# A change to a kernel

A Trainium2 kernel in raw Bass. Each change is traced through the code before it is run; then its result is given, and at the end why.

## The inputs

From the reference program:

~~~python
D_MODEL = 1024
BATCH = 1
SEQ = 2048
DEPTH = 1
DEC_BATCH = 8
DEC_SEQ = 8
PAST_LEN = 16384
PAGE_SIZE = 128
N_MIXERS = 2
SSM_WIDTH = D_MODEL // 2
SSM_GROUP = 16
SSM_GROUPS = SSM_WIDTH // SSM_GROUP
SSM_STATE = 64
SGU_WIDTH = D_MODEL
SGU_HEADS = 8
SGU_HEAD_DIM = SGU_WIDTH // SGU_HEADS
CHUNK = 128
N_EXPERT_GROUPS = 4
EXPERTS_PER_GROUP = 4
N_EXPERTS = N_EXPERT_GROUPS * EXPERTS_PER_GROUP
TOP_K = 2
D_EXPERT = D_MODEL // 4
EPS = 1e-6
kernel_name = "hybrid_s5_sgu_hmoe_step"
_drawn_inputs = setup_inputs
def setup_inputs(seed: int = 0) -> dict:
    key = jax.random.key(seed)
    ks = jax.random.split(key, 32)
    f32 = jnp.float32
    n = jnp.arange(SSM_STATE, dtype=f32)
    return {
        "x_prompt": _normal(ks[0], (BATCH, SEQ, D_MODEL), 1.0),
        "x_sample": _normal(ks[1], (DEC_BATCH, DEC_SEQ, D_MODEL), 1.0),
        "state_ssm_re": _normal(ks[2], (DEC_BATCH, SSM_GROUPS, SSM_STATE), 0.1),
        "state_ssm_im": _normal(ks[3], (DEC_BATCH, SSM_GROUPS, SSM_STATE), 0.1),
        "norm_mix": 1.0 + _normal(ks[4], (DEPTH, D_MODEL), 0.05),
        "norm_ffn": 1.0 + _normal(ks[5], (DEPTH, D_MODEL), 0.05),
        "norm_final": 1.0 + _normal(ks[6], (D_MODEL,), 0.05),
        "ssm_w_in": _normal(ks[7], (D_MODEL, SSM_WIDTH), D_MODEL ** -0.5),
        "ssm_lambda_re": -0.5 + _normal(ks[8], (SSM_GROUPS, SSM_STATE), 0.01),
        "ssm_lambda_im": math.pi * n[None, :] + _normal(ks[9], (SSM_GROUPS, SSM_STATE), 0.01),
        "ssm_log_step": jax.random.uniform(ks[10], (SSM_GROUPS,), f32, math.log(1e-3), math.log(1e-1)),
        "ssm_b_re": _normal(ks[11], (SSM_GROUPS, SSM_STATE, SSM_GROUP), (2 * SSM_GROUP) ** -0.5),
        "ssm_b_im": _normal(ks[12], (SSM_GROUPS, SSM_STATE, SSM_GROUP), (2 * SSM_GROUP) ** -0.5),
        "ssm_c_re": _normal(ks[13], (SSM_GROUPS, SSM_GROUP, SSM_STATE), (2 * SSM_STATE) ** -0.5),
        "ssm_c_im": _normal(ks[14], (SSM_GROUPS, SSM_GROUP, SSM_STATE), (2 * SSM_STATE) ** -0.5),
        "ssm_d": 1.0 + _normal(ks[15], (SSM_GROUPS, SSM_GROUP), 0.1),
        "ssm_w_out": _normal(ks[16], (SSM_WIDTH, 2 * D_MODEL), SSM_WIDTH ** -0.5),
        "sgu_w_in": _normal(ks[17], (D_MODEL, 2 * SGU_WIDTH), D_MODEL ** -0.5),
        "sgu_norm_g": 1.0 + _normal(ks[18], (SGU_WIDTH,), 0.05),
        "sgu_norm_b": _normal(ks[19], (SGU_WIDTH,), 0.02),
        "sgu_w_s": _normal(ks[20], (SGU_HEADS, CHUNK, CHUNK), CHUNK ** -0.5),
        "sgu_b_s": 1.0 + _normal(ks[21], (SGU_HEADS, CHUNK), 0.1),
        "sgu_w_out": _normal(ks[22], (SGU_WIDTH, D_MODEL), SGU_WIDTH ** -0.5),
        "moe_router_group": _normal(ks[23], (DEPTH, D_MODEL, N_EXPERT_GROUPS), D_MODEL ** -0.5),
        "moe_router_expert": _normal(ks[24], (DEPTH, D_MODEL, N_EXPERTS), D_MODEL ** -0.5),
        "moe_w_gate": _normal(ks[25], (DEPTH, N_EXPERTS, D_MODEL, D_EXPERT), D_MODEL ** -0.5),
        "moe_w_up": _normal(ks[26], (DEPTH, N_EXPERTS, D_MODEL, D_EXPERT), D_MODEL ** -0.5),
        "moe_w_down": _normal(ks[27], (DEPTH, N_EXPERTS, D_EXPERT, D_MODEL), D_EXPERT ** -0.5),
    }
def setup_inputs(seed=0):
    import zlib
    import numpy as np
    out = dict(_drawn_inputs(seed))
    spreads = {}
    factors = {}
    for name, (base, spread) in spreads.items():
        noise = np.random.default_rng([zlib.crc32(name.encode()), seed]).standard_normal(out[name].shape)
        drawn = base * np.exp(spread * noise) if base else spread * noise
        out[name] = jnp.asarray(drawn.astype(out[name].dtype))
    for name, factor in factors.items():
        out[name] = (out[name] * factor).astype(out[name].dtype)
    return out
~~~

## The kernel

This version passes the check below. Parts that the changes do not touch are left out, as marked.

~~~python
from contextlib import ExitStack
import concourse.bass as bass
from concourse import mybir
F32 = mybir.dt.float32
I32 = mybir.dt.int32
U32 = mybir.dt.uint32
F32R = mybir.dt.float32r
ALU = mybir.AluOpType
ACT = mybir.ActivationFunctionType
AX = mybir.AxisListType.X
ds = bass.ds
P = 128
D = 1024
SEQ, DECB, DECS = 2048, 8, 8
L = 8
NCH = DECB + SEQ // L
NP_CH = SEQ // L
NT = NCH * L
KD = D // P
W = 512
G, GC, ST = 32, 16, 64
PR = G // 2
CB = W // P
# ... lines 24 to 27 left out
DE = 256
SLOTS = (2 * NT + NE * (P - 1)) // P
EPS = 1e-6
INV_2PI = 0.15915494309189535
ROUND = 12582912.0
PI_HI, PI_MID, PI_LO = 6.28125, 0.0019350051879882812, 3.0199159819e-07
PI_IN = 3.1415925
RSQRT_SEED = 1597463007.0
EW = KD * 2 * DE + (DE // P) * D
CUTS, UP_CUTS = 3, 2
CW = EW // CUTS
PIECES = KD + 1
END = (4, 8, 9)
FULL = 2 * NT // P
GAP = 1024
C_EXP, C_AT, C_NEXT, C_COL = (i * SLOTS for i in range(4))
COLS, REC = NE * TT, 5
TOKEN, SUM_AT, OUT_AT, CW_, ROOT = range(REC)
BATCHES = ((0, 7), (7, 12), (12, 15), (15, TT))
ROUTE_A, POS_AT, ROUTE_B = (8, 13, 15), (10, 15), (10, 15)
# ... lines 48 to 53 stand in the diff
FILLS = 1 + 2 * (G // 4)
K_AT, TURN_AT, E_DVE = 11, 13, 5
RING = 8
AHEAD = 4
BIG = 65536.0
def hybrid_kernel(nc, x_rows, x_first, x_cols, s0, par, bc_in, d_in, gmix, gffn, gfin, w_in, w_out, w_route,
                  w_gu, w_dn, y_out, st_out):
    yD = nc.dram_tensor("y_by_block", (CB, P, 8, NCH), F32, kind="Internal").ap()
    x2D = nc.dram_tensor("x_mid", (NT, D), F32, kind="Internal").ap()
    sumD = nc.dram_tensor("x_sums", (NT, D), F32, kind="Internal").ap()
    tabD = nc.dram_tensor("records", (P * COLS, REC), F32, kind="Internal").ap()
    outer = ExitStack()
    with outer:
        scope = [outer]
        def sb(name, shape, dt=F32):
            return scope[0].enter_context(nc.sbuf_tensor(name, shape, dt))
        def sem(name):
            return outer.enter_context(nc.semaphore(name))
        def cut(ap, n):
            return ap[0:n]
        pbig = outer.enter_context(nc.psum_tensor("pbig", [P, 8, 512], F32))
# ... lines 75 to 91 left out
        U = sb("U", [P, G, NCH])
        FO = sb("FO", [P, 2, PR, DECB + 1])
        mix = ExitStack()
        scope[0] = mix
        E = sb("E", [P, 2, PR, L * GC])
        tabs = sb("tabs", [P, 2224])
        BC = tabs[:, 0:1024].rearrange("p (a r c) -> p a r c", a=4, c=GC)
        BB = tabs[:, 1024:1536].rearrange("p (a r c) -> p a r c", a=2, c=GC)
        PW = tabs[:, 1536:1968].rearrange("p (a l r) -> p a l r", a=3, r=PR)
        PH = tabs[:, 1968:2224].rearrange("p (a l r) -> p a l r", a=2, r=PR)
        WT = sb("WT", [P, 2, PR, NP_CH])
        CL = sb("CL", [P, 2, PR, (L + 1) * GC])
        PAR = sb("PAR", [P, 3, PR])
        s0_sb = sb("s0_sb", [P, 2, PR, DECB])
        d_sb = sb("d_sb", [P, G])
# ... lines 107 to 109 left out
        F0 = sb("F0", [P, 2, PR, DECB])
        asq = sb("asq", [P, TA])
        rin = sb("rin", [P, TA])
        epsc = sb("epsc", [P, 1])
        aonly = ExitStack()
        scope[0] = aonly
        w1L = sb("w1L", [P, KD, W], F32R)
        w1H = sb("w1H", [P, KD, W], F32R)
        xT = [sb(f"xT{b}", [P, KD, P]) for b in range(2)]
        xH = [sb(f"xH{b}", [P, KD, P], F32R) for b in range(2)]
        xL = [sb(f"xL{b}", [P, KD, P], F32R) for b in range(2)]
        us = sb("us", [P, G, L, GC])
        p1 = sb("p1", [P, (L + 1) * PR * GC // 2])
        Kp = sb("Kp", [P, 8, L * GC])
        kd = sb("kd", [P, 8, GC])
        w1 = U[:, :, :].rearrange("p g k -> p (g k)")[:, 0:KD * W].rearrange("p (k c) -> p k c", c=W)
        us8 = WT[0:DECB, :, :, :].rearrange("p a r k -> p (a r k)")[:, 0:L * W].rearrange("p (g j c) -> p g j c", j=L, c=GC)
        AN = Kp[:, :, :].rearrange("p g k -> p (g k)")[:, 0:5 * 9 * PR].rearrange("p (f l r) -> p f l r", f=5, l=9)
        wt_tmp = U[:, 24:G, DECB + HALF:NCH]
        bt8 = low[:, 2 * D:2 * D + 8 * GC].rearrange("p (r c) -> p r c", c=GC)
        bt = [p1[:, k * 8 * GC:(k + 1) * 8 * GC].rearrange("p (r c) -> p r c", c=GC) for k in range(4)]
        aonly.close()
        bonly = ExitStack()
# ... lines 133 to 141 stand in the diff
        cst = ExitStack()
        scope[0] = cst
        w2H, w2L = [None] * 4, [None] * 4
        w2H[2] = sb("w2H2", [P, CB, 512], F32R)
        ysH = [sb("ysH0", [P, CB, P], F32R)]
        ysL = [sb("ysL0", [P, CB, P], F32R)]
        ys = [sb("ys0", [P, CB, P])]
        logit = sb("logit", [P, TT, 20])
        late = sb("late", [P, 2, TT])
        eid = sb("eid", [P, 2, TT])
        place = sb("place", [P, 2, TT])
        high = sb("high", [P, 2, TT])
        tokf = sb("tokf", [P, TT])
        tokB = sb("tokB", [P, TT])
        desc = sb("desc", [P, 4])
        R1 = [sb(f"R1{i}", [P, TT]) for i in range(2)]
        ytail = sb("ytail", [P, 8, NCH])
        w2L[2] = sb("w2L2", [P, CB, 512], F32R)
        w2H[3] = sb("w2H3", [P, CB, 512], F32R)
        w2L[3] = sb("w2L3", [P, CB, 512], F32R)
# ... lines 162 to 168 left out
        xr = [U[:, 24:G, :].rearrange("p g k -> p (g k)")[:, b * D:(b + 1) * D] for b in range(2)]
# ... lines 170 to 198 left out
        WL = sb("WL", [P, 2 * EW], F32R)
        est = ExitStack()
        scope[0] = est
        xg = [sb(f"xg{r}", [P, D]) for r in range(RING)]
        xgH = [sb(f"xgH{b}", [P, KD, P], F32R) for b in range(2)]
        xgL = [sb(f"xgL{b}", [P, KD, P], F32R) for b in range(2)]
        sl = sb("sl", [P, DE])
        hh = [sb(f"hh{b}", [P, DE]) for b in range(2)]
        hTH = [sb(f"hTH{b}", [P, 2, P], F32R) for b in range(2)]
        hTL = [sb(f"hTL{b}", [P, 2, P], F32R) for b in range(2)]
        fo = [sb(f"fo{r}", [P, D]) for r in range(4)]
        ess = sb("ess", [P, 2])
        emean = sb("emean", [P, 2])
        eroot = sb("eroot", [P, 2])
        gap = sb("gap", [P, GAP])
        WH = sb("WH", [P, 2 * EW], F32R)
        WR = sb("WR", [P, EW])
        est.close()
        wst.close()
# ... lines 218 to 224 stand in the diff
            gat0 gat1 gat2 gat3 xgt_done xgt_evac xgt_lo gu_done h_done sl_done ht_done ht_evac hi_split lo_split dn_done dn_evac wts0 wts1 wts2
ag0 ag1 ag2 ag3 as0 as1 as2 as3 os0 os1 os2 os3 acc_sq mean_set root_set fo_done_e ht_hi""".split()
        S = {n: sem(n) for n in names}
        block = outer.enter_context(nc.Block())
        NC = 12
        def early(t, n=2):
            return isinstance(t, int) and t < n
        def used(eng, t):
            return eng.value_load(ctrl[0:1, ds(C_AT + t, 1)], min_val=0, max_val=EW) != SKIP
        def unused(eng, t):
            return eng.value_load(ctrl[0:1, ds(C_AT + t, 1)], min_val=0, max_val=EW) == SKIP
        class Chain:
            def __init__(self, eng, s):
                self.eng, self.s, self.n = eng, s, 0
            def go(self, ins):
                self.n += 1
                ins.then_inc(self.s, 1)
            def __call__(self, ins):
                self.go(ins)
                self.eng.wait_ge(self.s, self.n)
        def a_rows(t):
            return P if t else DECB * L
        @block.sync
        def _(sp):
            def x_load(t):
                b, rows = t % 2, a_rows(t)
                if t >= 2:
                    sp.wait_ge(S["xl_done"], t - 1)
                sp.dma_start(xT[b][:, :, 0:rows], x_cols[t][:, :, 0:rows]).then_inc(S[f"x_in{b}"], 16)
            def row_load(t):
# ... lines 255 to 259 left out
                else:
                    h, j = divmod(t - 1, L)
                    k = j * NCH + DECB + h * HALF
# ... lines 263 to 269 left out
            for dst_, src in ((BC[:, :, :, :], bc_in), (s0_sb[:, :, :, :], s0), (d_sb[:, :], d_in)):
# ... lines 271 to 276 left out
            for t in range(2, TA):
                x_load(t)
                row_load(t)
                if t == 2:
                    sp.wait_ge(S["us_done"], 1)
                    for j in range(L):
                        sp.dma_start(us8[:, :, j, :], us[j * DECB:(j + 1) * DECB, :, L - 1, :]).then_inc(S["us8_in"], 16)
            sp.wait_ge(S["um_done"], TA)
            sp.wait_ge(S["k_full"], G // 8)
            for n in range(G // 8):
                sp.wait_ge(S["t_zero"], n + 1)
# ... lines 288 to 290 left out
            sp.wait_ge(S["tr_done"], FILLS)
            sp.dma_start(w2[:, :, :], w_out).then_inc(S["wout_in"], 16)
            sp.wait_ge(S["sq_done"], TA)
            sp.dma_start(gl_b, gfin.partition_broadcast(P)).then_inc(S["gl_in"], 16)
            for cb in range(CB - 1):
                sp.wait_ge(S["gelu_done"], 8 * (cb + 1))
# ... lines 297 to 302 left out
            for q in range(4):
                sp.wait_ge(S["gelu_done"], 8 * cb + 2 * q + 2)
# ... lines 305 to 313 left out
            sp.wait_ge(S["fo_done"], 2 * PR)
            sp.dma_start(st_out, FO[:, :, :, :]).then_inc(S["st_stored"], 16)
# ... lines 316 to 341 left out
            table = tabD.rearrange("(p c) w -> p c w", p=P)
            sp.dma_start(tab[:, 0:1, :], table[:, 0:1, :]).then_inc(S["tab_first"], 16)
            sp.dma_start(tab[:, 1:COLS, :], table[:, 1:COLS, :]).then_inc(S["tab_ready"], 16)
# ... lines 345 to 352 left out
        def _(pool):
# ... lines 354 to 365 left out
            def cmul(ore, oim, are, aim, bre, bim, ta, tb):
                ch(pool.tensor_tensor(ta, are, bre, ALU.mult))
                ch(pool.tensor_tensor(ore, aim, bim, ALU.mult))
                ch(pool.tensor_tensor(ore, ta, ore, ALU.subtract))
# ... lines 370 to 379 left out
            for h in (slice(0, hp), slice(hp, PR)):
                cre, cim = over_d(BC[:, 2, :, :], h), over_d(BC[:, 3, :, :], h)
                wre, wimn = over_c(PW[:, 0, :, :], h), over_c(PW[:, 2, :, :], h)
                lre, lim = v4(CL[:, 0, h, :]), v4(CL[:, 1, h, :])
# ... lines 384 to 389 left out
                ch(pool.tensor_tensor(lim, ta, lim, ALU.subtract))
# ... lines 391 to 400 left out
            pool.wait_ge(S["tr_done"], 1)
            ch(pool.memset(WT[:, 0, :, 0:1], 1.0))
            ch(pool.memset(WT[:, 1, :, 0:1], 0.0))
            for l in range(8):
                n = 1 << l
                if n == NP_CH // 2:
                    pool.memset(p1[:, 0:1], 0.0).then_inc(S["wt_half"], 1)
                    pool.wait_ge(S["wt_half"], 1)
                h = slice(0, PR if n < NP_CH // 2 else hp)
                m = h.stop
                pre = PH[:, 0, l, h].unsqueeze(2).to_broadcast([P, m, n])
                pim = PH[:, 1, l, h].unsqueeze(2).to_broadcast([P, m, n])
                tl = p1[:, 0:m * n].rearrange("p (r k) -> p r k", k=n)
                cmul(WT[:, 0, h, n:2 * n], WT[:, 1, h, n:2 * n], WT[:, 0, h, 0:n], WT[:, 1, h, 0:n], pre, pim, tl, None)
            pre = PW[:, 0, L, :].unsqueeze(2).to_broadcast([P, PR, DECB])
            pim = PW[:, 1, L, :].unsqueeze(2).to_broadcast([P, PR, DECB])
            cmul(F0[:, 0, :, :], F0[:, 1, :, :], s0_sb[:, 0, :, :], s0_sb[:, 1, :, :], pre, pim,
                 p1[:, 0:PR * DECB].rearrange("p (r k) -> p r k", k=DECB), None)
            pool.memset(p1[:, 0:1], 0.0).then_inc(S["tabs_ready"], 1)
# ... lines 420 to 449 stand in the diff
                b, rows = t % 2, P if t < TF else LAST
                if part == 0:
                    if t == 0:
                        pool.wait_ge(S["y_in"], 16 * (CB - 1) * 8)
                        pool.wait_ge(S["v_done"], PR)
                    if t >= 2:
                        pool.wait_ge(S["ys_lo"], 2 * t - 2)
                    pool.tensor_copy(ys[b][:, 0:CB - 1, 0:rows], yflat[:, 0:CB - 1, t * P:t * P + rows]).then_inc(S["ys_done"], 1)
                else:
                    if t == 0:
                        pool.wait_ge(S["y_tail"], 16 * 8)
                    pool.tensor_copy(ys[b][:, CB - 1, 0:rows], ylast[:, t * P:t * P + rows]).then_inc(S["ys_done"], 1)
            c_copy(0, 0)
            pool.wait_ge(S["y_done"], G)
            pool.iota(desc[:, :], [[-1, 4]], base=4, channel_multiplier=0, allow_small_or_imprecise_dtypes=True).then_inc(S["consts"], 1)
            pool.iota(tokf[:, :], [[P, TT]], base=0, channel_multiplier=1, allow_small_or_imprecise_dtypes=True).then_inc(S["consts"], 1)
            pool.iota(tokB[:, :], [[P, TT]], base=int(BIG), channel_multiplier=1, allow_small_or_imprecise_dtypes=True).then_inc(S["consts"], 1)
            pool.iota(slotc[:, :], [[0, 1]], base=0, channel_multiplier=1, allow_small_or_imprecise_dtypes=True).then_inc(S["consts"], 1)
            def file_rows(t, batch):
# ... lines 469 to 474 left out
            for part in range(2):
                c_copy(1, part)
            ch(pool.memset(tab[:, :, :], 0.0))
            pool.iota(tab[:, :, SUM_AT:OUT_AT + 1].bitcast(U32), [[0, COLS], [0, 2]], base=int(BIG), channel_multiplier=0).then_inc(S["tab_set"], 1)
            for t in range(2, 15):
                for part in range(2):
                    c_copy(t, part)
# ... lines 482 to 484 left out
            for part in range(2):
                c_copy(15, part)
            for t in range(4, 7):
                file_rows(t, 0)
            for part in range(2):
                c_copy(16, part)
# ... lines 491 to 578 left out
        def _(act):
# ... lines 580 to 583 left out
            act.activation(sm[:, 4, :], sm[:, 1, :], ACT.Exp, scale=float(L)).then_inc(S["act_small"], 1)
            def x_hi(t):
                b, rows = t % 2, a_rows(t)
                act.wait_ge(S[f"x_in{b}"], 16 * (t // 2) + 16)
                if t >= 2:
                    act.wait_ge(S["um_done"], t - 1)
                act.activation(xH[b][:, :, 0:rows], xT[b][:, :, 0:rows], ACT.Copy).then_inc(S["xh_done"], 1)
            def x_root(t):
# ... lines 592 to 597 left out
                act.activation(rin[0:rows, t:t + 1], asq[0:rows, t:t + 1], ACT.Sqrt, scale=1.0 / D, bias=epsc[0:rows, :]).then_inc(S["std_done"], 1)
            def w1_hi(k):
                act.wait_ge(S[f"win{k}"], 16)
                act.activation(w1H[:, k, :], w1[:, k, :], ACT.Copy, scale=gm_sb[:, k:k + 1]).then_inc(S["w1_hi"], 1)
            def spread(q):
                act.wait_ge(S["tr_done"], q + 1)
                bank = pbig[:, 4 + q % 4, :]
                if q == 0:
                    act.wait_ge(S["w1_lo"], KD)
                    act.activation(U[:, :, 0:DECB], bank[:, 0:G * DECB].rearrange("p (g k) -> p g k", g=G), ACT.Copy).then_inc(S["ue_act"], 1)
                else:
                    h, f = divmod(q - 1, 8)
                    k = DECB + h * HALF
                    act.activation(U[:, 4 * f:4 * f + 4, k:k + HALF], bank.rearrange("p (g k) -> p g k", g=4), ACT.Copy).then_inc(S["ue_act"], 1)
            def k_out():
                act.wait_ge(S["k_done"], 1)
                for n in range(G // 8):
                    rows = slice(2 * n * GC, (2 * n + 1) * GC)
                    for h in range(2):
                        act.activation(Kp[rows, :, :].rearrange("c (r h) k -> c r h k", h=2)[:, :, h, :],
                                       pbig[rows, 6 + h, :].rearrange("p (g k) -> p g k", g=4), ACT.Copy).then_inc(S["k_evac"], 1)
            def turned(f):
                act.wait_ge(S["et_done"], f + 1)
                act.activation(E[:, :, 2 * f:2 * f + 2, :], pbig[:, 6 + f % 2, :].rearrange("p (a r m) -> p a r m", a=2, r=2), ACT.Copy).then_inc(S["et_evac"], 1)
# ... lines 622 to 634 left out
            for t in range(TA):
                if 1 <= t < TA - 1:
# ... lines 637 to 641 left out
                    for q in range(2, 9, 2):
                        spread(q)
                if t == K_AT:
                    k_out()
                if t >= TURN_AT:
                    turned(2 * (t - TURN_AT))
                    turned(2 * (t - TURN_AT) + 1)
            for q in range(10, FILLS, 2):
                spread(q)
            def b_gelu(r):
                for g in range(2):
                    act.wait_ge(S["y_done"], 2 * r + g + 1)
                    act.activation(U[:, 2 * r + g, :], pbig[:, 4 + 2 * (r % 2) + g, 0:NCH], ACT.Gelu_apprx_tanh).then_inc(S["gelu_done"], 1)
            def w2_hi(n):
                act.activation(w2H[n][:, :, :], w2[:, :, n * 512:(n + 1) * 512], ACT.Copy).then_inc(S["w2_hi"], 1)
            def c_y_hi(t, part):
                b, rows = t % 2, P if t < TF else LAST
                act.wait_ge(S["ys_done"], 2 * t + part + 1)
                if t >= 2 and part == 0:
# ... lines 661 to 668 stand in the diff
            b_gelu(PR - 2)
            act.wait_ge(S["turned_on"], 2 * PR)
            w2_hi(3)
            c_y_hi(0, 0)
            b_gelu(PR - 1)
            act.wait_ge(S["y_done"], G)
            w2_hi(0)
            w2_hi(1)
            def c_gate(t):
                rows = P if t < TF else LAST
                if t >= 1:
                    act.wait_ge(S["x2_done"], t)
                    act.wait_ge(S["ssq_done"], t)
                for n in range(2):
                    act.wait_ge(S["a_done"], 4 * t + 1 + n)
                    act.activation(sg[0:rows, n * 512:(n + 1) * 512], pbig[0:rows, 2 + n, :], ACT.Sigmoid).then_inc(S["sig_done"], 1)
            def c_square(t):
                b, rows = t % 2, P if t < TF else LAST
                act.wait_ge(S["x2_done"], t + 1)
                act.activation(sg[0:rows, :], x2[b][0:rows, :], ACT.Square, accum_out=ssq[0:rows, t:t + 1]).then_inc(S["ssq_done"], 1)
            def c_turned(t):
                rows = P if t < TF else LAST
                for n in range(2):
# ... lines 692 to 694 left out
                    act.activation(xnT[:, 4 * n:4 * n + 4, 0:rows],
                                   pbig[:, 4 + n, :].rearrange("p (a m) -> p a m", a=4)[:, :, 0:rows], ACT.Copy).then_inc(S["xt_evac"], 1)
            def c_routed(t):
# ... lines 698 to 700 left out
                act.activation(logit[0:rows, t, :], pbig[0:rows, 6, 0:20], ACT.Copy,
                               scale=rr[0:rows, t:t + 1]).then_inc(S["rl_evac"], 1)
# ... lines 703 to 708 left out
            def cut_hi(to, c):
                if c < UP_CUTS:
                    for k in range(4 * c, 4 * c + 4):
                        act.activation(WH[:, ds(to + k * 2 * DE, 2 * DE)], WR[:, k * 2 * DE:(k + 1) * 2 * DE], ACT.Copy,
                                       scale=gf_p[:, k:k + 1]).then_inc(S["hi_split"], 1)
                else:
                    act.activation(WH[:, ds(to + c * CW, CW)], WR[:, c * CW:(c + 1) * CW], ACT.Copy).then_inc(S["hi_split"], 1)
            c_y_hi(0, 1)
            for part in range(2):
                c_y_hi(1, part)
            for t in range(TT):
# ... lines 720 to 727 left out
                if t + 2 < TT:
                    for part in range(2):
                        c_y_hi(t + 2, part)
# ... lines 731 to 737 left out
            def e_x(s, b):
                if not early(s):
                    act.wait_ge(S["gu_done"], s - 1)
                for n in range(2):
                    act.wait_ge(S["xgt_done"], 2 * s + n + 1)
                    act.activation(xgH[b][:, 4 * n:4 * n + 4, :], pbig[:, 4 + n, :].rearrange("p (a m) -> p a m", a=4), ACT.Copy).then_inc(S["xgt_evac"], 1)
            def e_silu(s, b):
# ... lines 745 to 747 left out
                act.activation(sl[:, :], pbig[:, 6, 0:DE], ACT.Silu, scale=recs[:, s, ROOT:ROOT + 1]).then_inc(S["sl_done"], 1)
            def e_ht_hi(s, b):
# ... lines 750 to 752 left out
                act.activation(hTH[b][:, :, :], pbig[:, 7, 0:2 * P].rearrange("p (a m) -> p a m", a=2), ACT.Copy).then_inc(S["ht_hi"], 1)
# ... lines 754 to 813 left out
        def _(pe):
            def a_tile(t):
                b, rows = t % 2, a_rows(t)
                pe.wait_ge(S["xh_done"], t + 1)
                pe.wait_ge(S["xl_done"], t + 1)
                if t >= 3:
                    pe.wait_ge(S["us_done"], t - 2)
                for k in range(KD):
# ... lines 822 to 826 left out
                    mm = pe.matmul(out, xL[b][:, k, 0:rows], w1H[:, k, :], start=False, stop=(k == KD - 1))
                mm.then_inc(S["um_done"], 1)
            def a_spread(q):
# ... lines 830 to 834 left out
                if q == 0:
                    pe.wait_ge(S["us8_in"], 16 * L)
                    for g in range(G):
                        mm = pe.transpose(bank[:, g * DECB:(g + 1) * DECB], us8[:, g, :, :].rearrange("p j c -> p (j c)"), ident[0:DECB, 0:DECB])
                else:
# ... lines 840 to 842 left out
                    for n in range(4):
                        g = 4 * f + n
                        mm = pe.transpose(bank[:, n * P:(n + 1) * P], us[:, g, :, :].rearrange("p j c -> p (j c)"), ident[:, :])
                mm.then_inc(S["tr_done"], 1)
            def k_groups():
                pe.wait_ge(S["cl_ready"], 1)
                for q in range(4):
                    for a in range(2):
                        for n in range(G // 8):
                            for h in range(2):
                                r = 4 * n + q
                                mm = pe.matmul(pbig[2 * n * GC:(2 * n + 1) * GC, 6 + h, q * P:(q + 1) * P], BB[h * ST:(h + 1) * ST, a, r, :],
                                               CL[h * ST:(h + 1) * ST, a, r, 0:L * GC], start=(a == 0), stop=(a == 1))
                mm.then_inc(S["k_done"], 1)
            def e_spread(f):
                if f == 0:
                    pe.wait_ge(S["e_pool"], 1)
                    pe.wait_ge(S["e_dve"], 1)
                    pe.wait_ge(S["k_evac"], G // 4)
# ... lines 862 to 864 left out
                for a in range(2):
                    for r in range(2):
                        mm = pe.transpose(bank[:, (2 * a + r) * P:(2 * a + r + 1) * P], E[:, a, 2 * f + r, :], ident[:, :])
                mm.then_inc(S["et_done"], 1)
            pe.wait_ge(S["c_pool"], 1)
            for t in range(TA):
# ... lines 871 to 881 left out
            for q in range(9, FILLS):
                a_spread(q)
            def b_state(r):
                b = r % 2
                if r == 0:
                    pe.wait_ge(S["ue_act"], 5)
                    pe.wait_ge(S["et_evac"], PR // 2)
                if r % 2 == 0:
                    q = 9 + r // 2
                    pe.wait_ge(S["ue_dve" if q % 2 else "ue_act"], q // 2 + 1)
                if r >= 2:
                    pe.wait_ge(S["v_used"], r - 1)
                for a in range(2):
                    for g in range(2):
                        h = g * ST
                        mm = pe.matmul(pbig[h:h + ST, 2 * b + a, 0:NCH], E[:, a, r, h:h + ST], U[:, 2 * r + g, :], start=True, stop=True)
                mm.then_inc(S["v_done"], 1)
            def b_out(r):
                b = r % 2
                if r == 0:
                    pe.wait_ge(S["ue_act"], 9)
# ... lines 903 to 921 stand in the diff
                if r + 2 < PR:
                    b_state(r + 2)
                b_out(r)
            pe.wait_ge(S["v_used"], PR)
            def c_proj(t, ns, ks=range(CB)):
                b, rows = t % 2, P if t < TF else LAST
                for n in ns:
                    if n == 2 or t == 0:
                        pe.wait_ge(S["ys_lo"], 2 * t + 1)
                    if t == 0:
                        pe.wait_ge(S["w2_lo"], (2, 3, 0, 1).index(n) + 1)
                    else:
                        pe.wait_ge(S["sig_done" if n >= 2 else "x2_done"], 2 * t - 3 + n if n >= 2 else t)
                    for k in ks:
                        if k == CB - 1:
                            pe.wait_ge(S["ys_lo"], 2 * t + 2)
                        pe.matmul(pbig[0:rows, n, :], ysH[b][:, k, 0:rows], w2H[n][:, k, :], start=(k == 0), stop=False)
                        pe.matmul(pbig[0:rows, n, :], ysH[b][:, k, 0:rows], w2L[n][:, k, :], start=False, stop=False)
                        mm = pe.matmul(pbig[0:rows, n, :], ysL[b][:, k, 0:rows], w2H[n][:, k, :], start=False, stop=(k == CB - 1))
                    if k == CB - 1:
                        mm.then_inc(S["a_done"], 1)
            def c_turn(t):
                b, rows = t % 2, P if t < TF else LAST
                pe.wait_ge(S["x2_done"], t + 1)
                for n in range(2):
                    if t >= 1:
                        pe.wait_ge(S["xt_evac"], 2 * t - 1 + n)
                    for k in range(4):
                        mm = pe.transpose(pbig[:, 4 + n, k * P:k * P + rows], x2[b][0:rows, (4 * n + k) * P:(4 * n + k + 1) * P],
                                          ident[0:rows, 0:rows])
                    mm.then_inc(S["xt_done"], 1)
            def c_logit(t):
# ... lines 954 to 957 left out
                for k in range(KD):
                    mm = pe.matmul(pbig[0:rows, 6, 0:20], xnT[:, k, 0:rows], wr_sb[:, k, :], start=(k == 0), stop=(k == KD - 1))
                mm.then_inc(S["rl_done"], 1)
# ... lines 961 to 968 left out
            for t in range(TT):
                if t == 0:
                    c_proj(0, (2, 3, 0, 1), range(CB - 1))
                    c_proj(0, (2, 3, 0, 1), (CB - 1,))
                    pe.wait_ge(S["gelu_done"], G)
# ... lines 974 to 995 left out
            for c in range(4):
                mm = pe.matmul(pbig[0:1, 1, c * SLOTS:(c + 1) * SLOTS], words_f[:, c:c + 1], ident[:, 0:SLOTS], start=True, stop=True)
            mm.then_inc(S["words_done"], 1)
            pe.wait_ge(S["ctl_done"], 1)
            pe.nop().then_inc(S["dn_done"], 1)
            def e_turn(s, r):
                pe.wait_ge(S[f"gat{r % 4}"], 4 * (s - r % 4) + 16)
                for n in range(2):
# ... lines 1004 to 1006 left out
                    for k in range(4):
                        mm = pe.transpose(pbig[:, 4 + n, k * P:(k + 1) * P], xg[r][:, (4 * n + k) * P:(4 * n + k + 1) * P], ident[:, :])
                    mm.then_inc(S["xgt_done"], 1)
            def e_up(s, b, off, e):
# ... lines 1011 to 1020 left out
                for k in range(KD):
                    mm = pe.matmul(pbig[:, 6, :], xgL[b][:, k, :], WH[:, ds(off + k * 2 * DE, 2 * DE)], start=False, stop=(k == KD - 1))
                mm.then_inc(S["gu_done"], 1)
            def e_hturn(s, b):
# ... lines 1025 to 1027 left out
                for k in range(2):
                    mm = pe.transpose(pbig[:, 7, k * P:(k + 1) * P], hh[b][:, k * P:(k + 1) * P], ident[:, :])
                mm.then_inc(S["ht_done"], 1)
            def e_down(s, b, off, e):
# ... lines 1032 to 1036 left out
                for n in range(2):
                    for k in range(2):
# ... lines 1039 to 1041 left out
                        mm = pe.matmul(pbig[:, n, :], hTL[b][:, k, :], WH[:, w], start=False, stop=(k == 1))
                mm.then_inc(S["dn_done"], 1)
# ... lines 1044 to 1080 left out
        def _(dve):
# ... lines 1082 to 1095 left out
            ch(ts(n_, n_, ROUND, None, ALU.subtract))
# ... lines 1097 to 1101 left out
            def w1_lo(k):
                dve.wait_ge(S["w1_hi"], k + 1)
                stt(w1L[:, k, :], w1[:, k, :], gm_sb[:, k:k + 1], w1H[:, k, :].bitcast(F32), ALU.mult, ALU.subtract).then_inc(S["w1_lo"], 1)
            def x_lo(t):
                b, rows = t % 2, a_rows(t)
                dve.wait_ge(S["xh_done"], t + 1)
                tt(xL[b][:, :, 0:rows], xT[b][:, :, 0:rows], xH[b][:, :, 0:rows].bitcast(F32), ALU.subtract).then_inc(S["xl_done"], 1)
            def x_scale(t):
# ... lines 1110 to 1115 left out
                if t == L + 1:
                    for q in range(1, 9, 2):
                        spread(q)
                    dve.wait_ge(S["tr_done"], 9)
                dve.wait_ge(S["um_done"], t + 1)
                ts(us[0:rows, :, j, :], pbig[0:rows, t % 3, :].rearrange("p (g c) -> p g c", c=GC), rin[0:rows, t:t + 1], None, ALU.mult).then_inc(S["us_done"], 1)
            def spread(q):
                dve.wait_ge(S["tr_done"], q + 1)
                h, f = divmod(q - 1, 8)
                k = DECB + h * HALF
                dve.tensor_copy(U[:, 4 * f:4 * f + 4, k:k + HALF], pbig[:, 4 + q % 4, :].rearrange("p (g k) -> p g k", g=4)).then_inc(S["ue_dve"], 1)
            def cmul(ore, oim, are, aim, bre, bim, tmp):
# ... lines 1128 to 1132 left out
                ch.go(tt(ore, ta, tb, ALU.subtract))
# ... lines 1134 to 1158 left out
            def inputs_turned():
# ... lines 1160 to 1172 left out
                ch(tt(ci, q[0], q[1], ALU.subtract))
                ch(tt(ci, ci, den, ALU.mult))
                dve.wait_ge(S["bc_in"], 48)
                for h in range(2):
                    r = slice(8 * h, 8 * h + 8)
# ... lines 1178 to 1180 left out
            def e_table(j):
                bre, bim = BB[:, 0, :, :], BB[:, 1, :, :]
                for h in range(2):
                    r = slice(8 * h, 8 * h + 8)
# ... lines 1185 to 1189 left out
            def k_diagonal():
                for n in range(G // 8):
                    p = slice(2 * n * GC, (2 * n + 1) * GC)
# ... lines 1193 to 1195 left out
                    tt(Kp[p, :, 0:GC], Kp[p, :, 0:GC], kd[p, :, :], ALU.add).then_inc(S["k_full"], 1)
            def turn_table(part):
                n, h = NP_CH // 2, slice(8, PR)
# ... lines 1199 to 1202 left out
                if part == 0:
# ... lines 1204 to 1206 left out
                    ch(tt(ore, wt_tmp, ore, ALU.subtract))
# ... lines 1208 to 1211 left out
                    dve.memset(sm[:, 9, :], 0.0).then_inc(S["wt_rest"], 1)
            for t in range(TA):
                if 1 <= t < TA - 1:
                    x_lo(t + 1)
                if t == 0:
                    powers()
                if t == 1:
                    inputs_turned()
                if 3 <= t < 3 + E_DVE:
                    e_table(t - 3)
                if t == 2 + E_DVE:
                    dve.memset(sm[:, 9, :], 0.0).then_inc(S["e_dve"], 1)
                if t == K_AT + 1:
                    k_diagonal()
                if t in (TA - 2, TA - 1):
                    turn_table(t - TA + 2)
                x_scale(t)
            for q in range(9, FILLS, 2):
                spread(q)
# ... lines 1231 to 1264 stand in the diff
                k = slice(0, CB - 1) if part == 0 else slice(CB - 1, CB)
                tt(ysL[b][:, k, 0:rows], ys[b][:, k, 0:rows], ysH[b][:, k, 0:rows].bitcast(F32), ALU.subtract).then_inc(S["ys_lo"], 1)
            def w2_lo(n):
# ... lines 1268 to 1274 stand in the diff
            w2_lo(0)
            w2_lo(1)
            dve.wait_ge(S["rt_in"], 32)
            dve.wait_ge(S["y_done"], G)
            for k in range(KD):
                ts(wr_sb[:, k, :], wr_sb[:, k, :], gf_p[:, k:k + 1], None, ALU.mult).then_inc(S["wr_scaled"], 1)
            dve.memset(rr[:, :], 0.0).then_inc(S["rr_zero"], 1)
            dve.wait_ge(S["rr_zero"], 1)
            def c_mix(t):
                b, rows = t % 2, P if t < TF else LAST
                at = [0]
                def lk(ins):
                    at[0] += 1
                    ins.then_inc(S["dchc"], 1)
                    dve.wait_ge(S["dchc"], NC * t + at[0])
                dve.wait_ge(S[f"xr_in{b}"], 8 * (t - b) + 16)
                if t >= 2:
                    dve.wait_ge(S[f"x2_st{b}"], 16 * (t - b))
                    dve.wait_ge(S["xt_done"], 2 * t - 2)
# ... lines 1294 to 1316 left out
            def route_a(n):
                lo, hi = BATCHES[n]
                T_, B_, m = slice(lo, hi), slice(0, hi - lo), hi - lo
# ... lines 1320 to 1334 left out
                tt(R3[0][:, T_, :], logit[:, T_, 0:NG], peak[0][:, B_, 0:1].to_broadcast([P, m, 4]), ALU.subtract).then_inc(S["exp_in"], 1)
# ... lines 1336 to 1338 left out
                dch.go(tt(gap5[:, B_, :], mx2, mx1, ALU.subtract))
# ... lines 1340 to 1355 left out
            def route_b(n):
                lo, hi = BATCHES[n]
                T_, m = slice(lo, hi), hi - lo
# ... lines 1359 to 1388 left out
            def cut_piece(to, e, k):
                if k < KD:
                    w = ds(to + k * 2 * DE, 2 * DE)
                    dve.wait_ge(S["hi_split"], e * PIECES + (k + 1))
                    stt(WL[:, w], WR[:, k * 2 * DE:(k + 1) * 2 * DE], gf_p[:, k:k + 1], WH[:, w].bitcast(F32),
                        ALU.mult, ALU.subtract).then_inc(S["lo_split"], 1)
                else:
                    w = ds(to + UP_CUTS * CW, CW)
                    dve.wait_ge(S["hi_split"], e * PIECES + PIECES)
                    tt(WL[:, w], WR[:, UP_CUTS * CW:], WH[:, w].bitcast(F32), ALU.subtract).then_inc(S["lo_split"], 1)
# ... lines 1399 to 1402 left out
            for part in range(2):
                c_y_lo(1, part)
            for t in range(TT):
                c_mix(t)
                if t + 2 < TT:
                    for part in range(2):
                        c_y_lo(t + 2, part)
# ... lines 1410 to 1435 left out
            dch.go(tt(h_, slotc[:, :], beg, ALU.subtract))
# ... lines 1437 to 1458 left out
            def e_x_lo(s, b):
                for n in range(2):
# ... lines 1461 to 1463 left out
                    tt(xgL[b][:, 4 * n:4 * n + 4, :], pbig[:, 4 + n, :].rearrange("p (a m) -> p a m", a=4),
                       xgH[b][:, 4 * n:4 * n + 4, :].bitcast(F32), ALU.subtract).then_inc(S["xgt_lo"], 1)
# ... lines 1466 to 1470 left out
            def e_ht(s, b):
# ... lines 1472 to 1475 left out
                tt(hTL[b][:, :, :], ht, hTH[b][:, :, :].bitcast(F32), ALU.subtract).then_inc(S["ht_evac"], 1)
# ... lines 1477 to 1546 left out
def kernel(**inputs):
# ... lines 1548 to 1551 left out
    def order(p, s):
        rows = np.concatenate([s.reshape(NCH - NP_CH, L, -1), p.reshape(NP_CH, L, -1)], 0)
        return np.ascontiguousarray(rows.transpose(1, 0, 2))
    def states(x):
        x = x.reshape(x.shape[:-2] + (PR, 2, ST))
# ... lines 1557 to 1561 left out
    sample = x[:, :DECB].reshape(L * DECB, D)
    tiles = [np.concatenate([sample, np.zeros((P - L * DECB, D), x.dtype)], 0)]
    for h in range(2):
        tiles += [x[j, DECB + h * HALF:DECB + (h + 1) * HALF] for j in range(L)]
    x_cols = np.stack(tiles, 0).reshape(TA, P, KD, P).transpose(0, 3, 2, 1)
    s0 = np.stack([states(a["state_ssm_re"]), states(a["state_ssm_im"])], 1)
    step = np.broadcast_to(a["ssm_log_step"][:, None], (G, ST))
    par = np.stack([states(v) for v in (a["ssm_lambda_re"], a["ssm_lambda_im"], step)], 1)
    def chans(v):
        return v.reshape(PR, 2, ST, GC).transpose(1, 2, 0, 3).reshape(P, PR, GC)
    bc = np.stack([chans(a["ssm_b_re"]), chans(a["ssm_b_im"]),
                   chans(a["ssm_c_re"].transpose(0, 2, 1)), chans(a["ssm_c_im"].transpose(0, 2, 1))], 1)
    dd = np.broadcast_to(a["ssm_d"].T[None], (L, GC, G)).reshape(P, G)
# ... lines 1575 to 1592 left out
    st_out = nc.dram_tensor("out_st", (P, 2, PR, DECB + 1), F32, kind="ExternalOutput").ap()
# ... lines 1594 to 1596 left out
    y = np.asarray(r.results[0]["out_y"]).reshape(L, NCH, D).transpose(1, 0, 2)
    st = np.asarray(r.results[0]["out_st"]).reshape(2, ST, 2, PR, DECB + 1)
    st = st.transpose(2, 4, 3, 0, 1).reshape(2, DECB + 1, G, ST)
    c = np.ascontiguousarray
    return (c(y[DECB:].reshape(1, SEQ, D)), c(y[:DECB].reshape(DECB, DECS, D)),
            c(st[0, DECB:]), c(st[1, DECB:]), c(st[0, :DECB]), c(st[1, :DECB]), None)
~~~

## The check

Each version is built for the chip and then run in the instruction-level simulator with its race detector on. The run must end, and the outputs must be finite and agree with the reference within bounds. A version can fail by a data race, a semaphore race, a deadlock, NaN or inf, wrong values, a read of memory that it has not written, or a refusal by the build. The simulator fills memory that was never written with NaN and refuses most reads of bytes that still belong to an earlier tile.

## Change 1, to the kernel above

~~~diff
--- before.py
+++ after.py
@@ -48,6 +48,7 @@
 SKIP = 1
 MOST = max(hi - lo for lo, hi in BATCHES)
 FIRST = 4
+SB = 3
 NQ = 1 + NG
 TA = 1 + 2 * L
 HALF = NP_CH // 2
@@ -133,9 +134,11 @@
         scope[0] = bonly
         T = sb("T", [P, G, L * GC])
         r1 = [sb(f"r1{b}", [P, 2, NP_CH]) for b in range(2)]
-        r2 = [sb(f"r2{b}", [P, 2, NP_CH]) for b in range(3)]
-        z = [sb(f"z{b}", [P, 2, NP_CH]) for b in range(2)]
-        Sp = [sb(f"Sp{b}", [P, 2, NCH + 1]) for b in range(2)]
+        r2 = sb("r2", [P, 2, NP_CH])
+        z = sb("z", [P, 2, NP_CH])
+        Sc = [sb(f"Sc{b}", [P, 2, NCH + 1]) for b in range(SB)]
+        Ss = [sb(f"Ss{b}", [P, 2, NCH + 1]) for b in range(SB)]
+        CLn = sb("CLn", [P, PR, L * GC])
         w2 = sb("w2", [P, CB, 2 * D])
         bonly.close()
         mix.close()
@@ -218,7 +221,7 @@
         names = """par_in gm_in bc_in win0 win1 win2 win3 win4 win5 win6 win7 rt_in gl_in dch act_small c_g1 c_pool eps_set ld_done
             x_in0 x_in1 xrow_in0 xrow_in1 w1_hi w1_lo xh_done xl_done sq_done std_done rin_done um_done us_done us8_in tr_done ue_act ue_dve
             pws_ready pool_chain cl_ready e_pool e_dve wt_half tabs_ready wt_rest k_done k_evac k_full et_done et_evac
-            t_zero t_in0 t_in1 t_in2 t_in3 v_done v_used rot_done z_done scan_done turned_on sp_zero sp_done fo_done y_done gelu_done
+            t_zero t_in0 t_in1 t_in2 t_in3 v_done v_used rot_done z_done scan_done turned_on sp_zero sp_head cl_neg fo_done y_done gelu_done
             y_stored y_in y_tail st_stored
             wout_in w2_hi w2_lo ys_done ys_hi ys_lo a_done sig_done x2_done xr_in0 xr_in1 x2_st0 x2_st1 wr_scaled rr_zero xt_done xt_evac rl_done rl_evac ssq_done dchc
             dchd exp_d consts tab_set tab_clear d_ready pos_done pos_read idx_done tab_in tab_first tab_ready tot_done words_set words_done ctl_done exp_in rec_set
@@ -420,30 +423,18 @@
             pool.wait_ge(S["um_done"], TA)
             pool.wait_ge(S["xl_done"], TA)
             pool.memset(T[:, 0:8, :], 0.0).then_inc(S["t_zero"], 1)
-            for b in range(2):
-                pool.memset(Sp[b][:, :, DECB:DECB + 1], 0.0).then_inc(S["sp_zero"], 1)
-            def b_mix(r):
-                b, q = r % 2, r % 3
-                pool.wait_ge(S["rot_done"], 2 * r + 2)
-                pool.tensor_tensor(z[b][:, 0, :], r1[b][:, 0, :], r2[q][:, 1, :], ALU.add).then_inc(S["z_done"], 1)
-                pool.tensor_tensor(z[b][:, 1, :], r1[b][:, 1, :], r2[q][:, 0, :], ALU.subtract).then_inc(S["z_done"], 1)
-            def b_states(r):
-                b, q = r % 2, r % 3
-                if r >= 2:
-                    pool.wait_ge(S["y_done"], 2 * r - 2)
-                pool.tensor_copy(Sp[b][:, :, 0:DECB], s0_sb[:, :, r, :]).then_inc(S["sp_done"], 1)
+            for b in range(SB):
+                pool.memset(Sc[b][:, :, DECB:DECB + 1], 0.0).then_inc(S["sp_zero"], 1)
+                pool.memset(Ss[b][:, :, 0:DECB + 1], 0.0).then_inc(S["sp_zero"], 1)
+            def b_final(r):
+                b = r % SB
                 pool.wait_ge(S["turned_on"], 2 * r + 2)
-                pool.tensor_tensor(Sp[b][:, 0, DECB + 1:NCH + 1], z[b][:, 0, :], r2[q][:, 1, :], ALU.subtract).then_inc(S["sp_done"], 1)
-                pool.tensor_tensor(Sp[b][:, 1, DECB + 1:NCH + 1], z[b][:, 1, :], r2[q][:, 0, :], ALU.add).then_inc(S["sp_done"], 1)
-                pool.wait_ge(S["sp_done"], 3 * r + 3)
-                pool.tensor_copy(FO[:, :, r, DECB:DECB + 1], Sp[b][:, :, NCH:NCH + 1]).then_inc(S["fo_done"], 2)
-            b_mix(0)
+                pool.tensor_tensor(FO[:, 0, r, DECB:DECB + 1], Sc[b][:, 0, NCH:NCH + 1], Ss[b][:, 1, NCH:NCH + 1], ALU.subtract).then_inc(S["fo_done"], 1)
+                pool.tensor_tensor(FO[:, 1, r, DECB:DECB + 1], Sc[b][:, 1, NCH:NCH + 1], Ss[b][:, 0, NCH:NCH + 1], ALU.add).then_inc(S["fo_done"], 1)
             for r in range(PR):
-                if r + 1 < PR:
-                    b_mix(r + 1)
                 if r < 3:
                     pool.memset(T[:, 8 * r + 8:8 * r + 16, :], 0.0).then_inc(S["t_zero"], 1)
-                b_states(r)
+                b_final(r)
             yflat = U[:, :, :].rearrange("p (b i) k -> p b (i k)", b=CB)
             ylast = ytail[:, :, :].rearrange("p i k -> p (i k)")
             def c_copy(t, part):
@@ -661,8 +652,24 @@
                     act.wait_ge(S["a_done"], 4 * t - 4)
                 k = slice(0, CB - 1) if part == 0 else slice(CB - 1, CB)
                 act.activation(ysH[b][:, k, 0:rows], ys[b][:, k, 0:rows], ACT.Copy).then_inc(S["ys_hi"], 1)
+            def b_head(r):
+                act.activation(Sc[r % SB][:, :, 0:DECB], s0_sb[:, :, r, :], ACT.Copy).then_inc(S["sp_head"], 1)
+            def cl_turned(h):
+                r = slice(8 * h, 8 * h + 8)
+                act.activation(CLn[:, r, :], CL[:, 0, r, GC:(L + 1) * GC], ACT.Copy, scale=-1.0).then_inc(S["cl_neg"], 1)
+            act.wait_ge(S["um_done"], TA)
+            act.wait_ge(S["xl_done"], TA)
+            act.wait_ge(S["tr_done"], FILLS)
+            act.wait_ge(S["k_full"], G // 8)
+            for r in range(SB):
+                b_head(r)
+            for h in range(2):
+                cl_turned(h)
             for r in range(PR - 2):
                 b_gelu(r)
+                if r + SB < PR:
+                    act.wait_ge(S["y_done"], 2 * r + 2)
+                    b_head(r + SB)
             act.wait_ge(S["wout_in"], 16)
             act.wait_ge(S["v_done"], PR)
             w2_hi(2)
@@ -903,19 +910,28 @@
                     pe.wait_ge(S["ue_dve"], 8)
                 if r % 4 == 0:
                     pe.wait_ge(S[f"t_in{r // 4}"], 16 * L)
-                pe.wait_ge(S["sp_done"], 3 * r + 3)
-                pe.wait_ge(S["sp_zero"], 2)
+                if r % 8 == 0:
+                    pe.wait_ge(S["cl_neg"], r // 8 + 1)
+                pe.wait_ge(S["sp_zero"], 2 * SB)
+                pe.wait_ge(S["sp_head"], r + 1)
                 if r >= 2:
                     pe.wait_ge(S["gelu_done"], 2 * r - 2)
+                q = r % SB
                 outs = [pbig[:, 4 + 2 * b + g, 0:NCH] for g in range(2)]
                 for g in range(2):
                     pe.matmul(outs[g], T[:, 2 * r + g, :], U[:, 2 * r + g, :], start=True, stop=False)
+                def part(table, states, last):
+                    for g in range(2):
+                        h = slice(g * ST, (g + 1) * ST)
+                        mm = pe.matmul(outs[g], table[h, :], states[h, 0:NCH], start=False, stop=last)
+                        if last:
+                            mm.then_inc(S["y_done"], 1)
+                pe.wait_ge(S["turned_on"], 2 * r + 1)
                 for a in range(2):
-                    for g in range(2):
-                        h = g * ST
-                        mm = pe.matmul(outs[g], CL[h:h + ST, a, r, GC:(L + 1) * GC], Sp[b][h:h + ST, a, 0:NCH], start=False, stop=(a == 1))
-                        if a == 1:
-                            mm.then_inc(S["y_done"], 1)
+                    part(CL[:, a, r, GC:(L + 1) * GC], Sc[q][:, a, :], False)
+                pe.wait_ge(S["turned_on"], 2 * r + 2)
+                part(CL[:, 1, r, GC:(L + 1) * GC], Ss[q][:, 0, :], False)
+                part(CLn[:, r, :], Ss[q][:, 1, :], True)
             b_state(0)
             b_state(1)
             for r in range(PR):
@@ -1231,34 +1247,53 @@
             dve.wait_ge(S["tabs_ready"], 1)
             dve.wait_ge(S["um_done"], TA)
             dve.wait_ge(S["xh_done"], TA)
+            dve.wait_ge(S["k_full"], G // 8)
             dve.wait_ge(S["tr_done"], FILLS)
             def turns(r):
                 return [WT[:, a:a + 1, r, :].to_broadcast([P, 2, NP_CH]) for a in range(2)]
             def b_rot(r):
-                b, q = r % 2, r % 3
+                b = r % 2
                 v = pbig[:, 2 * b:2 * b + 2, DECB:NCH]
                 dve.wait_ge(S["v_done"], r + 1)
-                if r >= 2:
-                    dve.wait_ge(S["turned_on"], 2 * r - 2)
+                if r >= 1:
+                    dve.wait_ge(S["z_done"], 2 * r)
                 tt(r1[b][:, :, :], v, turns(r)[0], ALU.mult).then_inc(S["rot_done"], 1)
-                if r >= 3:
-                    dve.wait_ge(S["sp_done"], 3 * r - 6)
-                tt(r2[q][:, :, :], v, turns(r)[1], ALU.mult).then_inc(S["rot_done"], 1)
+                tt(r2[:, :, :], v, turns(r)[1], ALU.mult).then_inc(S["rot_done"], 1)
                 tt(FO[:, :, r, 0:DECB], pbig[:, 2 * b:2 * b + 2, 0:DECB], F0[:, :, r, :], ALU.add).then_inc(S["v_used"], 1)
             def b_scan(r):
-                b, q = r % 2, r % 3
+                b = r % 2
                 dve.wait_ge(S["z_done"], 2 * r + 2)
                 mg = mag8[:, r:r + 1].to_broadcast([P, NP_CH])
                 for a in range(2):
-                    dve.tensor_tensor_scan(r1[b][:, a, :], mg, z[b][:, a, :], 0.0, ALU.mult, ALU.add).then_inc(S["scan_done"], 1)
+                    dve.tensor_tensor_scan(r1[b][:, a, :], mg, z[:, a, :], 0.0, ALU.mult, ALU.add).then_inc(S["scan_done"], 1)
+            def b_mix(r):
+                b = r % 2
+                dve.wait_ge(S["rot_done"], 2 * r + 2)
+                if r >= 1:
+                    dve.wait_ge(S["scan_done"], 2 * r - 1)
+                tt(z[:, 0, :], r1[b][:, 0, :], r2[:, 1, :], ALU.add).then_inc(S["z_done"], 1)
+                if r >= 1:
+                    dve.wait_ge(S["scan_done"], 2 * r)
+                tt(z[:, 1, :], r1[b][:, 1, :], r2[:, 0, :], ALU.subtract).then_inc(S["z_done"], 1)
+            def b_turn(r):
+                b, q = r % 2, r % SB
+                if r >= SB:
+                    dve.wait_ge(S["y_done"], 2 * (r - SB) + 2)
+                    dve.wait_ge(S["fo_done"], 2 * (r - SB) + 2)
                 dve.wait_ge(S["scan_done"], 2 * r + 2)
-                tt(z[b][:, :, :], r1[b][:, :, :], turns(r)[0], ALU.mult).then_inc(S["turned_on"], 1)
-                tt(r2[q][:, :, :], r1[b][:, :, :], turns(r)[1], ALU.mult).then_inc(S["turned_on"], 1)
+                tt(Sc[q][:, :, DECB + 1:NCH + 1], r1[b][:, :, :], turns(r)[0], ALU.mult).then_inc(S["turned_on"], 1)
+                tt(Ss[q][:, :, DECB + 1:NCH + 1], r1[b][:, :, :], turns(r)[1], ALU.mult).then_inc(S["turned_on"], 1)
             b_rot(0)
+            b_mix(0)
             for r in range(PR):
                 if r + 1 < PR:
+                    if r >= 1:
+                        dve.wait_ge(S["turned_on"], 2 * r)
                     b_rot(r + 1)
                 b_scan(r)
+                if r + 1 < PR:
+                    b_mix(r + 1)
+                b_turn(r)
             def c_y_lo(t, part):
                 b, rows = t % 2, P if t < TF else LAST
                 dve.wait_ge(S["ys_hi"], 2 * t + part + 1)
@@ -1268,7 +1303,8 @@
                 m = (2, 3, 0, 1).index(n)
                 dve.wait_ge(S["w2_hi"], m + 1)
                 tt(w2L[n][:, :, :], w2[:, :, n * 512:(n + 1) * 512], w2H[n][:, :, :].bitcast(F32), ALU.subtract).then_inc(S["w2_lo"], 1)
-            dve.wait_ge(S["sp_done"], 3 * PR)
+            dve.wait_ge(S["turned_on"], 2 * PR)
+            dve.wait_ge(S["fo_done"], 2 * PR)
             w2_lo(2)
             c_y_lo(0, 0)
             w2_lo(3)
~~~

### Trace

**Step 1. Hunks in order.**
- `SB = 3`: a new constant.
- Buffers: `r2` 3→1, `z` 2→1, and `Sp` ×2 replaced by `Sc` ×3, `Ss` ×3 and `CLn`; `w2` moves up.
- Semaphores: `sp_done` goes; `sp_head` and `cl_neg` come.
- Pool: memsets into `Sc`/`Ss`; `b_mix` and `b_states` leave; `b_final` writes `FO`.
- - ACT: `b_head`, `cl_turned`, four opening waits, and a head after each of gelus 0 to 12.
- PE: `b_out` multiplies four state parts.
- DVE: `b_mix` and `b_turn` arrive, and the loop is reordered.
- DVE tail: waits on `turned_on` and `fo_done`.

**Step 2. Space, in bytes per partition from the base shared by `aonly` and `bonly`.**
- `aonly`: `w1L` 0–16384, `w1H` –32768, `xT` –40960, `xH` –49152, `xL` –57344, `us` –73728, `p1` –78336, `Kp` –82432, `kd` –82944.
- `bonly`, with NCH = 264: `T` 0–16384, `r1` –20480, `r2` –22528, `z` –24576, `Sc` (2120 each) –30936, `Ss` –37296, `CLn` –45488, `w2` –78256.

The peak stays with `aonly`, so space is not refused. Before the change `w2` ended at 67728, unpadded. Now it covers `p1` and stops 80 bytes short of `Kp`.

**Step 3. May `w2` be loaded over `p1`, `us`, `xL` and `xH`?** The load stands behind `um_done` TA, `k_full` 4, `t_zero` 4 and `tr_done` FILLS. PE has finished `xH` and `xL` by `um_done`, and `us` by `tr_done`. DVE's reads of `xH` come before `xl_done`, for which PE waited. Pool's last printed write of `p1` is the memset behind `tabs_ready`, before all four `t_zero` memsets on the FIFO Pool queue. DVE's possible use of `bt` comes before `k_diagonal`, hence before `k_full`. `turn_table` shows `wt_tmp`, which lies in `U`.

**Step 4. Does `w2` touch `Kp`?** The DMAs from `Kp` into `T` are among lines left out, and sp shows no wait for their completion before the `w2` load. DMA issue order would not protect them. Unpadded, 78256 < 78336 and the ranges are disjoint. If each 2120-byte tensor were rounded to 32 bytes, six paddings of 24 would put the end at 78400, 64 bytes into `Kp`. Nothing printed shows raw tensors being rounded, and the Trainium skill does not say. This stays a residual risk.

**Step 5. Early writes into the other old buffers.** `Sc` lies in `w1H`, `Ss` in `w1H`/`xT`, and `CLn` in `xT`/`xH`. Pool and ACT both wait for `um_done` TA and `xl_done` TA. DVE waits for `um_done` and `xh_done`, and its own `x_lo` work is behind `um_done` through PE. The old readers are finished.

**Step 6. Who fills each column?** In `Sc`, ACT writes 0:8, Pool writes 8, DVE writes 9:265. In `Ss`, Pool zeroes 0:9 and DVE writes 9:265. PE waits for `sp_zero` 6 (two increments for each of three slots), `sp_head` r+1 and `turned_on`. Every byte of `states[h, 0:NCH]` has a writer. Column 264 is read only by Pool.

**Step 7. ACT's new inputs.** `b_head` reads `s0_sb`, yet ACT shows no `bc_in` wait beside it. DVE waits for `bc_in` 48 in `inputs_turned`, before the `k_full` increments at t = 12, and ACT waits for `k_full` 4. That closes the load. For `CL`, PE waited for `cl_ready` before `k_done`, and `k_full` is downstream. `Copy` with a scale of -1 is a legal SBUF to SBUF activation.

**Step 8. DVE by hand.**
- Start: `b_rot(0)` makes `rot_done` 2; `b_mix(0)` waits for it and makes `z_done` 2.
- r = 0: `b_rot(1)` waits `z_done` 2, so the single `r2` is free, and writes `r1[1]`. `b_scan(0)` waits `z_done` 2 and overwrites `r1[0]` after the mix has read it. `b_mix(1)` waits `rot_done` 4, `scan_done` 1 for `z[0]` and 2 for `z[1]`. `b_turn(0)` waits `scan_done` 2 and makes `turned_on` 2.
- r = 1: `turned_on` 2 frees `r1[0]` before `b_rot(2)`.
- r = 7: `turned_on` 14 covers turn 6; `b_rot(8)` waits `z_done` 16; `b_turn(7)` refills slot 1 behind `y_done` 10 and `fo_done` 10, exactly the end of r = 4.
- r = 15: no rotation or mix; scan 32 and turn 32 finish.

Same-engine read-after-write on DVE needs a wait or an explicit drain; the Trainium skill's VectorE page warns of it. Each producer here is followed by its wait.

**Step 9. Slots against ACT and Pool.** After gelu r, ACT waits `y_done` 2r+2 and then `b_head(r+3)` reuses that slot; r runs to 13, with heads up to 15 issued at r = 12. `b_final` writes once with each of two increments, so `fo_done` still totals 32. The store at 2·PR also covers DVE's `FO` writes, since `turned_on` 32 follows the last `v_used` on DVE.

**Step 10. Deadlock.** `b_out(0)` needs `turned_on` 2, which does not need PE beyond `b_state(0)` and `b_state(1)`. `b_state(r+2)` needs `v_used` r+1, given by `b_rot(r)` in the previous DVE trip. `b_turn(3)` needs `y_done` 2, whose T loads need `t_zero` 1. `b_out(4)` needs `t_zero` 2, issued before `b_final(0)`. The fourth `t_zero` follows `b_final(1)`, which needs only `turned_on` 4. The `w2` load does not hold up ACT before gelu 13. No cycle appears.

**Step 11. PSUM and values.** For each g the T matmul starts its own bank, 4+2b+g, and only the last part stops; one group per bank, reused after `gelu_done` 2r-2. The old state was re = Sc0 - Ss1, im = Sc1 + Ss0. The new sum CL0·Sc0 + CL1·Sc1 + CL1·Ss0 - CL0·Ss1 is the same, and `FO` uses the same signs. Both `b_final` operands are in SBUF, legal for Pool.

**Step 12. Later overlays.** `WT` is freed by `turned_on` 32 for `w2H[3]` and `w2L[2]`; `CL` and `CLn` are done at `y_done` G, the states only with `fo_done` 2·PR as well. Lines 162–198 hold buffers that cannot be placed here, and `w2` now reaches higher.

**Step 13. Weighing.** No fault is established. The riskiest new access is the `w2` load over `p1` beside `Kp`; `t_zero` and `k_full` close `p1`, and 80 bytes separate it from `Kp`. A race there, through padding or an unseen overlay, is the main alternative. The forecast is a pass.

Verdict before the run: it passes the check (chance of passing: 70 in 100).

### Result

The version failed with a data race.

~~~text
RaceCondition: Single-core race (core 0)
WRITE(w2) without proper synchronization with prior op READ(Kp) that updates t_in0 to 128, but this WRITE only waited on t_in0 >= 0. Both are SDMA packets (numbered per (queue, engine) ring, over the whole run, in the order their producers registered them): prior is packets on HWDGE queue of SP (qSPDynamicHW) engines 0,1,2,3,4,5,6,7,8,9,10,11,12,13,14,15 (#64 on engine 0); current is packets on HWDGE queue of SP (qSPDynamicHW) engines 0,1,2,3,4,5,6,7,8,9,10,11,12,13,14,15 (#89 on engine 0): the two DMAs spray these bytes over their engines differently (or the simulator does not know which engi [cut]
Prior Instruction I-150 :  SP DMACopy out=[dt.float32@T_set+458864:[[4096, 16], [128, 8], [1, 16]]] in=[dt.float32@Kp_set:[[1024, 16], [128, 8], [1, 16]]] queue=qSPDynamicHW mode=Copy oob_is_err=True cce_op=AluOpType.bypass single_packet=False ant_dge_precooked=False  update:S[t_in0]+=16
Current Instruction I-179 :  SP DMACopy wait:S[tr_done]>=17 out=[dt.float32@w2_set:[[8192, 128], [1, 8192]]] in=[dt.float32@in_w_out_set:[[8192, 128], [1, 8192]]] queue=qSPDynamicHW mode=Copy oob_is_err=True cce_op=AluOpType.bypass single_packet=False ant_dge_precooked=True  update:S[wout_in]+=16
~~~

## Trying a fix

Step 4 found it. The prior is the `Kp` read that brings `t_in0` to 128, 16·L; the `w2` write itself carries only the wait for `tr_done` 17. The overlap bears out its padded end, 78400 against 78336. A repair that keeps this layout must order the load after all four groups' reads.

~~~diff
--- before.py
+++ after.py
@@ -293,4 +293,6 @@
                                  Kp[2 * n * GC:(2 * n + 1) * GC, :, 0:(L - i) * GC]).then_inc(S[f"t_in{n}"], 16)
             sp.wait_ge(S["tr_done"], FILLS)
+            for n in range(G // 8):
+                sp.wait_ge(S[f"t_in{n}"], 16 * L)
             sp.dma_start(w2[:, :, :], w_out).then_inc(S["wout_in"], 16)
             sp.wait_ge(S["sq_done"], TA)
~~~

The full counts of `t_in0` to `t_in3` show that all reads of `Kp` have ended before `w2` is written. PE already waits for the same 16·L on each, and their `t_zero` waits stand earlier on sp, so no deadlock or new space arises. The remaining risk is a second overlap of the moved `w2`, or of `Sc`, `Ss` and `CLn`, with buffers in left-out lines; it lowers the chance moderately. Chance of passing: 75 in 100.

The patched version passed the check.

The pass confirms that the missing order was on the reads of `Kp`; it does not show the padded end of 78400, and the patched version was not run on a chip. The patch cures the fault: every group's copies have landed before `w2` is written. It gives up the overlap of the `w2` load with those copies. A layout in which `w2` ends below `Kp` would be another place to mend.

## Why change 1 failed

A later DMA may overwrite bytes that an earlier DMA reads only where the write is ordered after the read. Within one ring, that is one queue of one DMA engine, a later packet's write comes after an earlier packet's read. Across engines nothing orders them, so the write needs something that shows the earlier DMA's reads complete, such as a wait for the full count of its completion semaphore. Here both DMAs are on the queue of SP, but the message reports that they spray these bytes over their engines differently. sp's waits on `k_full` and `t_zero` cover what precedes the `Kp` reads, not their completion. Before the change `w2` ended at 67776 with each tensor rounded up to 32 bytes, below `p1`, so distance was the protection.

The Trainium skill's DMA page says that nothing orders DMAs across the 16 engines. A chip could therefore copy `w_out` words into `T`; not run.

The trace in hindsight. Step 4 reached the exact place and computed the figure that fits: "six paddings of 24 would put the end at 78400, 64 bytes into `Kp`". It then set this aside because "Nothing printed shows raw tensors being rounded", and step 13 built its pass on the unpadded 80 bytes. Step 2's "stops 80 bytes short of `Kp`" is false: the race shows that the ranges meet, and rounding to 32 bytes, likely though no printed line states it, accounts for that. Step 13's "80 bytes separate it from `Kp`" is false for the same reason.

The printed code did show how little the layout could absorb: 2120 is not a multiple of 32, and `Sc` and `Ss` hold six such tensors. Step 4 had also seen that no printed wait on sp covers the completion of the `Kp` copies, so the safety of the load hung on the margin alone. The four waits of the patched version remove that dependence.

The synchronization and sign checks in steps 8 to 11 hold on recount.

To carry over. When a change moves a DMA destination so near a buffer that an earlier DMA may still read that rounding of the tensors could close the gap, sum the layout with each tensor rounded up (here 32 bytes fits). If the ranges then overlap, look for an order of the write after the read. Unless the bytes go through the same ring in both DMAs, ring order does not give it; a wait for the full count of the earlier DMA's completion semaphore, made directly or through another engine, does.
